# A change to a kernel

A Trainium2 kernel in Tile for eight cores. Each change is traced through the code before it is run; then its result is given, and at the end why.

## The inputs

From the reference program:

~~~python
D_MODEL = 1024
BATCH = 1
SEQ = 256
DEPTH = 2
N_A_LAYERS = max(1, DEPTH // 2)
N_B_LAYERS = DEPTH - N_A_LAYERS
D_RNN = D_MODEL
N_RG_BLOCKS = 8
RG_BW = D_RNN // N_RG_BLOCKS
CONV_WIDTH = 4
RG_C = 8.0
N_HEADS = 8
HEAD_DIM = 128
D_ATTN = N_HEADS * HEAD_DIM
MOBA_BLOCK = 256
MOBA_TOPK = 3
Q_CHUNK = 64
ROPE_THETA = 10000.0
EPS = 1e-6
NEG_INF = -1e30
kernel_name = "hawk_moba_yoco_hybrid"
_drawn_inputs = setup_float32
def setup_float32(seed: int = 0) -> dict:
    key = jax.random.key(0)
    ks = jax.random.split(key, 24)
    f32 = jnp.float32
    nA, nB = N_A_LAYERS, N_B_LAYERS
    def nrm(k, shape, scale):
        return jax.random.normal(k, shape, f32) * scale
    x = jax.random.normal(ks[0], (BATCH, SEQ, D_MODEL), f32)
    a_norm = 1.0 + nrm(ks[1], (nA, D_MODEL), 0.02)
    a_in_w = nrm(ks[2], (nA, D_MODEL, 2 * D_RNN), D_MODEL ** -0.5)
    a_conv_w = nrm(ks[3], (nA, CONV_WIDTH, D_RNN), CONV_WIDTH ** -0.5)
    a_conv_b = nrm(ks[4], (nA, D_RNN), 0.02)
    a_r_w = nrm(ks[5], (nA, N_RG_BLOCKS, RG_BW, RG_BW), RG_BW ** -0.5)
    a_r_b = nrm(ks[6], (nA, D_RNN), 0.02)
    a_i_w = nrm(ks[7], (nA, N_RG_BLOCKS, RG_BW, RG_BW), RG_BW ** -0.5)
    a_i_b = nrm(ks[8], (nA, D_RNN), 0.02)
    a_c = jax.random.uniform(ks[9], (nA, D_RNN), f32, 0.9, 0.999)
    a_base = a_c ** (1.0 / RG_C)
    a_lambda = jnp.log(a_base) - jnp.log1p(-a_base)
    a_out_w = nrm(ks[10], (nA, D_RNN, D_MODEL), D_RNN ** -0.5)
    kv_norm = 1.0 + nrm(ks[11], (D_MODEL,), 0.02)
    kv_w = nrm(ks[12], (D_MODEL, 2 * D_ATTN), D_MODEL ** -0.5)
    k_norm = 1.0 + nrm(ks[13], (HEAD_DIM,), 0.02)
    b_norm = 1.0 + nrm(ks[14], (nB, D_MODEL), 0.02)
    b_in_w = nrm(ks[15], (nB, D_MODEL, 2 * D_ATTN), D_MODEL ** -0.5)
    q_norm = 1.0 + nrm(ks[16], (nB, HEAD_DIM), 0.02)
    b_out_w = nrm(ks[17], (nB, D_ATTN, D_MODEL), D_ATTN ** -0.5)
    return {"x": x, "a_norm": a_norm, "a_in_w": a_in_w, "a_conv_w": a_conv_w, "a_conv_b": a_conv_b,
            "a_r_w": a_r_w, "a_r_b": a_r_b, "a_i_w": a_i_w, "a_i_b": a_i_b, "a_lambda": a_lambda,
            "a_out_w": a_out_w, "kv_norm": kv_norm, "kv_w": kv_w, "k_norm": k_norm,
            "b_norm": b_norm, "b_in_w": b_in_w, "q_norm": q_norm, "b_out_w": b_out_w}
def setup_float32(seed=0):
    import zlib
    import numpy as np
    out = dict(_drawn_inputs(seed))
    spreads = {}
    factors = {'a_norm': 6.02,
     'a_r_b': 8.0,
     'a_i_b': 8.0,
     'kv_norm': 8.0,
     'k_norm': 8.0,
     'b_norm': 8.0,
     'q_norm': 8.0}
    for name, (base, spread) in spreads.items():
        noise = np.random.default_rng([zlib.crc32(name.encode()), seed]).standard_normal(out[name].shape)
        drawn = base * np.exp(spread * noise) if base else spread * noise
        out[name] = __import__('jax').numpy.asarray(drawn.astype(out[name].dtype))
    for name, factor in factors.items():
        out[name] = (out[name] * factor).astype(out[name].dtype)
    return out
def setup_inputs():
    return {k: jnp.asarray(v).astype(jnp.bfloat16) for k, v in setup_float32(0).items()}
~~~

## The kernel

This version passes the check below.

~~~python
import math
import numpy as np
import concourse.bass as bass
from concourse import mybir
BF = mybir.dt.bfloat16
HF = mybir.dt.float16
F32 = mybir.dt.float32
AF = mybir.ActivationFunctionType
ALU = mybir.AluOpType
P = 128
EPS = 1e-6
NEG = -1e30
RG_C = 8.0
SYNC = mybir.DependencyInfo(mybir.DependencyClass.Sync, mybir.DependencyReason.DATA)
def input_shard_spec():
    c = ("core_a", "core_b", "hbm")
    return {
        "a_conv_w": (None, None, c),
        "a_conv_b": (None, c),
        "a_r_w": (None, c, None, None),
        "a_r_b": (None, c),
        "a_i_w": (None, c, None, None),
        "a_i_b": (None, c),
        "a_lambda": (None, c),
        "a_out_w": (None, None, c),
        "b_out_w": (None, None, c),
    }
def rope_table():
    half = 64
    inv = 10000.0 ** (-np.arange(half, dtype=np.float32) / np.float32(half))
    ang = inv[:, None].astype(np.float32) * np.arange(256, dtype=np.float32)[None, :]
    ang = np.concatenate([ang, ang], axis=0)
    return np.stack([np.cos(ang), np.sin(ang)], axis=1).astype(np.float32)
def kernel(tc, ins, outs):
    nc = tc.nc
    tab_d = nc.inline_tensor(rope_table(), name="rope_tab")
    with tc.tile_pool(name="sb", bufs=1) as sb, tc.tile_pool(
        name="ps", bufs=1, space=bass.MemoryType.PSUM
    ) as pp:
        with tc.manual_schedule():
            body(tc, nc, ins, outs[0], tab_d, sb, pp)
def body(tc, nc, ins, out, tab_d, sb, pp):
    def ps(bank, shape, dt=F32):
        return pp.tile(shape, dt, name="ps_" + bank, tag=bank)
    def st(shape, dt, name):
        return sb.tile(shape, dt, name=name)
    V, S, G, PE, SY = nc.vector, nc.scalar, nc.gpsimd, nc.tensor, nc.sync
    x = ins["x"]
    y = [st([P, P], HF, f"y{t}") for t in range(2)]
    yg = [st([P, 8, P], HF, f"yg{t}") for t in range(2)]
    x2b = [st([P, P], HF, f"x2b{t}") for t in range(2)]
    x2g = [st([P, 8, P], HF, f"x2g{t}") for t in range(2)]
    og = [st([P, P], HF, f"og{t}") for t in range(2)]
    ogg = [st([P, 8, P], HF, f"ogg{t}") for t in range(2)]
    ob = [st([P, P], BF, f"ob{t}") for t in range(2)]
    obg = [st([P, 8, P], BF, f"obg{t}") for t in range(2)]
    bufs = yg + x2g + ogg + obg
    xt = [st([P, 1024], BF, f"x{t}") for t in range(2)]
    wA = st([P, 2, 8, P], BF, "wA")
    prmA = st([8, P], BF, "prmA")
    prmB = st([8, P], BF, "prmB")
    prmC = st([18, P], BF, "prmC")
    rw = st([P, 2, P], BF, "rw")
    xc = st([P, 2, P], BF, "xc")
    wAo = st([P, 8, P], BF, "wAo")
    wBo = st([P, 8, P], BF, "wBo")
    W4r = st([P, 4, 8, P], BF, "W4r")
    W4 = st([P, 4, 8, P], HF, "W4")
    tab = st([P, 2, 256], F32, "tab")
    wa_src = ins["a_in_w"][0].rearrange("(k p) n -> p k n", p=P)
    kv_src = ins["kv_w"].rearrange("(k p) n -> p k n", p=P)
    b_src = ins["b_in_w"][0].rearrange("(k p) n -> p k n", p=P)
    ident = st([P, P], BF, "ident")
    mask = st([P, P], BF, "mask")
    rot = st([P, P], BF, "rot")
    idh = st([P, P], HF, "idh")
    ones = st([P, P], BF, "ones")
    onef = st([P, 1], F32, "onef")
    mhalf = st([P, 2], F32, "mhalf")
    epsb = st([P, 1], F32, "epsb")
    xbn = st([P, 4 + 256], HF, "xbn")
    wrm = st([P, 512], BF, "wrm")
    with tc.collective(
        replica_groups=[list(range(8))], shared_outs=[b[:] for b in bufs], sems=8
    ) as cc:
        def gather(i, dst, src):
            inc = cc.remote_dma_broadcast_einops(
                dst[:], src[:], remote_sem=cc.sems[i], repeat="R p f -> S p R f"
            )
            cc.wait_inc(cc.sems[i], inc, acquire=[dst[:]])
        SY.dma_start(xt[0][:], x[0, 0:P, :])
        S.preload_act_table_set("softplus")
        S.dma_start(prmA[:], ins["a_norm"][0].rearrange("(k p) -> k p", p=P))
        SY.dma_start(xt[1][:], x[0, P : 2 * P, :])
        SY.dma_start(prmB[0:4], ins["a_conv_w"][0])
        acol = S.partition_id() * P
        S.dma_start(wA[:, 0], wa_src[:, :, bass.ds(acol, P)])
        SY.dma_start(rw[:, 0], ins["a_r_w"][0, 0])
        SY.dma_start(rw[:, 1], ins["a_i_w"][0, 0])
        S.dma_start(wA[:, 1], wa_src[:, :, bass.ds(acol + 1024, P)])
        col = SY.partition_id() * P
        SY.dma_start(wAo[:], ins["a_out_w"][0].rearrange("(k p) n -> p k n", p=P))
        SY.dma_start(W4r[:, 0], kv_src[:, :, bass.ds(col, P)])
        SY.dma_start(W4r[:, 1], b_src[:, :, bass.ds(col, P)])
        SY.dma_start(xc[:], x[0].rearrange("(t p) d -> p t d", p=P)[:, :, bass.ds(col, P)])
        SY.dma_start(tab[:], tab_d[:, :, :])
        SY.dma_start(W4r[:, 2, 0:4], b_src[:, 0:4, bass.ds(col + 1024, P)])
        V.memset(ones[:], 1.0)
        V.memset(wrm[:], 0.0)
        V.memset(onef[:], 1.0)
        V.memset(mhalf[:], -0.5)
        V.memset(epsb[:], EPS)
        V.memset(xbn[:, 0:4], 0.0)
        G.memset(ident[:], 0.0)
        G.affine_select(
            ident[:], ident[:], pattern=[[-1, P]], base=0, channel_multiplier=1,
            compare_op=ALU.not_equal, fill=1.0,
        )
        for row, nm in ((4, "a_lambda"), (5, "a_r_b"), (6, "a_i_b"), (7, "a_conv_b")):
            G.dma_start(prmB[row : row + 1], ins[nm][:, :])
        wps = ps("h", [P, 512])
        def warm(n, w=512):
            for _ in range(n):
                PE.matmul(wps[:, 0:w], ones[:], wrm[:, 0:w], start=True, stop=True)
        warm(5)
        V.tensor_copy(idh[:], ident[:])
        an = st([P, 8], BF, "an")
        anf = st([P, 8], F32, "anf")
        xT = [st([P, 8, P], HF, f"xT{t}") for t in range(2)]
        ss = st([P, 2], F32, "ss")
        rs = st([P, 2], F32, "rs")
        dg = st([P, 2, P], HF, "dg")
        junk = st([P, 1024], BF, "junk")
        xp = [[ps("bcde"[2 * t + h], [P, 4, P], BF) for h in range(2)] for t in range(2)]
        for k in range(8):
            PE.transpose(xp[0][k // 4][:, k % 4], xt[0][:, k * P : (k + 1) * P], ident[:])
            if k == 1:
                anp = ps("a", [P, 8], BF)
                PE.transpose(anp[:], prmA[:], ident[0:8, 0:8])
        for k in range(8):
            PE.transpose(xp[1][k // 4][:, k % 4], xt[1][:, k * P : (k + 1) * P], ident[:])
        warm(2, 256)
        def evac(t, h):
            ks = slice(4 * h, 4 * h + 4)
            V.tensor_tensor(
                xT[t][:, ks], xp[t][h][:], an[:, ks].unsqueeze(2).to_broadcast([P, 4, P]), ALU.mult
            )
        def rstd(t):
            tt = slice(t, t + 1)
            V.tensor_scalar(ss[:, tt], ss[:, tt], 1.0 / 1024, EPS, ALU.mult, ALU.add)
            G.tensor_tensor(rs[:, tt], ss[:, tt], mhalf[:, tt], ALU.pow)
        V.tensor_copy(an[:], anp[:])
        V.tensor_copy(anf[:], anp[:])
        evac(0, 0)
        evac(0, 1)
        for t in range(2):
            S.activation(junk[:], xt[t][:], AF.Square, accum_out=ss[:, t : t + 1])
        rstd(0)
        evac(1, 0)
        rstd(1)
        V.tensor_scalar(dg[:, 0], ident[:], rs[:, 0:1], None, ALU.mult)
        V.tensor_tensor(
            xT[1][:, 4:6], xp[1][1][:, 0:2], an[:, 4:6].unsqueeze(2).to_broadcast([P, 2, P]), ALU.mult
        )
        for k in (6, 7):
            S.activation(xT[1][:, k], xp[1][1][:, k - 4], AF.Copy, scale=anf[:, k : k + 1])
        prB = ps("a", [P, 8], BF)
        prb = st([P, 8], F32, "prb")
        prh = st([P, 8], BF, "prh")
        rbc_ps = ps("f", [P, 2, P])
        xb_ps = ps("g", [P, 2, P])
        for k in range(8):
            PE.matmul(xb_ps[:, 0], wA[:, 0, k], xT[0][:, k], start=k == 0, stop=k == 7)
        PE.transpose(prB[:], prmB[:], ident[0:8, 0:8])
        PE.matmul(rbc_ps[:, 0], ones[:], dg[:, 0], start=True, stop=True)
        for k in range(8):
            PE.matmul(xb_ps[:, 1], wA[:, 0, k], xT[1][:, k], start=k == 0, stop=k == 7)
        V.tensor_copy(prh[:], prB[:])
        V.tensor_scalar(dg[:, 1], ident[:], rs[:, 1:2], None, ALU.mult)
        PE.matmul(rbc_ps[:, 1], ones[:], dg[:, 1], start=True, stop=True)
        V.tensor_copy(prb[:], prB[:])
        rwk = st([P, 3, 4, P], HF, "rwk")
        for k in range(4):
            V.tensor_scalar(rwk[:, 0, k], rw[:, 0], prb[:, k : k + 1], None, ALU.mult)
        rbc = st([P, 2, P], F32, "rbc")
        sp = st([P, 1], F32, "sp")
        S.copy(rbc[:], rbc_ps[:])
        S.activation(sp[:], prb[:, 4:5], AF.Softplus, scale=-1.0)
        S.preload_act_table_set("exp_and_others")
        V.tensor_tensor(
            xbn[:, 4:260].rearrange("p (t f) -> p t f", t=2), xb_ps[:], rbc[:], ALU.mult
        )
        for k in range(4):
            G.tensor_scalar(rwk[:, 2, k], ident[:], prb[:, k : k + 1], None, ALU.mult)
        ri_ps = ps("b", [P, 2, 256])
        gb_ps = ps("a", [P, 2])
        for g in range(2):
            PE.matmul(gb_ps[:, g : g + 1], rw[:, g], prh[:, 7:8], start=True, stop=True)
        for k in range(4):
            PE.matmul(ri_ps[:, 0], rwk[:, 0, k], xbn[:, 1 + k : 257 + k], start=k == 0, stop=k == 3)
        gb = st([P, 2], F32, "gb")
        sp4 = st([P, 1], F32, "sp4")
        V.tensor_tensor(gb[:], gb_ps[:], prb[:, 5:7], ALU.add)
        V.tensor_scalar(gb[:], gb[:], 0.5, None, ALU.mult)
        V.tensor_scalar(sp4[:], sp[:], RG_C / 2, None, ALU.mult)
        for k in range(4):
            V.tensor_scalar(rwk[:, 1, k], rw[:, 1], prb[:, k : k + 1], None, ALU.mult)
        ii_ps = ps("c", [P, 256])
        for k in range(4):
            PE.matmul(ii_ps[:], rwk[:, 1, k], xbn[:, 1 + k : 257 + k], start=k == 0, stop=k == 3)
        g_ps = ps("d", [P, 2, P])
        cv_ps = ps("e", [P, 256])
        for t in range(2):
            for k in range(8):
                PE.matmul(g_ps[:, t], wA[:, 1, k], xT[t][:, k], start=k == 0, stop=k == 7)
        for k in range(4):
            PE.matmul(cv_ps[:], rwk[:, 2, k], xbn[:, 1 + k : 257 + k], start=k == 0, stop=k == 3)
        for row, nm in ((0, "kv_norm"), (8, "b_norm")):
            src = ins[nm][:] if nm == "kv_norm" else ins[nm][0]
            G.dma_start(prmC[row : row + 8], src.rearrange("(k p) -> k p", p=P))
        G.dma_start(prmC[16:17], ins["k_norm"][:].unsqueeze(0))
        G.dma_start(prmC[17:18], ins["q_norm"][:, :])
        gn = st([P, 2, P], F32, "gn")
        tr = st([P, 256], F32, "tr")
        u = st([P, 256], F32, "u")
        a = st([P, 256], F32, "a")
        tl = st([P, 256], F32, "tl")
        w = st([P, 256], F32, "w")
        ti = st([P, 256], F32, "ti")
        tg = st([P, 2, P], F32, "tg")
        bt = st([P, 256], F32, "bt")
        hs = st([P, 256], F32, "hs")
        S.activation(tr[:], ri_ps[:, 0], AF.Tanh, bias=gb[:, 0:1], scale=0.5)
        V.tensor_scalar(u[:], tr[:], 1.0, sp4[:], ALU.add, ALU.mult)
        S.activation(ti[:], ii_ps[:], AF.Tanh, bias=gb[:, 1:2], scale=0.5)
        S.activation(a[:], u[:], AF.Exp, scale=-1.0)
        S.activation(tl[:], u[:], AF.Tanh)
        V.tensor_tensor(gn[:], g_ps[:], rbc[:], ALU.mult)
        S.activation(tg[:], gn[:], AF.Tanh, scale=0.5)
        S.preload_act_table_set("sqrt_and_others")
        V.tensor_tensor(w[:], a[:], a[:], ALU.mult)
        V.scalar_tensor_tensor(w[:], w[:], 1.0, tl[:], ALU.add, ALU.mult)
        for t in range(2):
            tt = slice(t * P, (t + 1) * P)
            S.activation(w[:, tt], w[:, tt], AF.Sqrt, scale=1.0 / 16)
        S.preload_act_table_set("natural_log_exp_and_others")
        V.tensor_scalar(bt[:], cv_ps[:], prb[:, 7:8], None, ALU.add)
        V.scalar_tensor_tensor(bt[:], ti[:], 1.0, bt[:], ALU.add, ALU.mult)
        V.scalar_tensor_tensor(gn[:], tg[:], 1.0, gn[:], ALU.add, ALU.mult)
        warm(12)
        prC = ps("a", [P, 18], BF)
        PE.transpose(prC[:], prmC[:], ident[0:18, 0:18])
        prc = st([P, 18], F32, "prc")
        V.tensor_copy(prc[:], prC[:])
        V.tensor_scalar(prc[:, 17:18], prc[:, 17:18], 1.0 / math.sqrt(P), None, ALU.mult)
        x2p = [ps("eg"[t], [P, P]) for t in range(2)]
        for t in range(2):
            PE.matmul(x2p[t][:], xc[:, t], ident[:], start=True, stop=False)
        warm(6)
        for t in range(2):
            tt = slice(t * P, (t + 1) * P)
            V.tensor_tensor(bt[:, tt], bt[:, tt], w[:, tt], ALU.mult)
            V.tensor_tensor_scan(
                hs[:, tt], a[:, tt], bt[:, tt],
                0.0 if t == 0 else hs[:, t * P - 1 : t * P], ALU.mult, ALU.add,
            )
            yi = V.tensor_tensor(y[t][:], hs[:, tt], gn[:, t], ALU.mult)
            gather(t, yg[t], y[t])
        d = SY.dma_start(W4r[:, 2, 4:8], b_src[:, 4:8, bass.ds(col + 1024, P)])
        tc.add_manual_dep(d.ins, yi.ins.name, SYNC, reason="send first")
        G.memset(mask[:], 0.0)
        G.affine_select(
            mask[:], mask[:], pattern=[[-1, P]], base=0, channel_multiplier=1,
            compare_op=ALU.is_ge, fill=NEG,
        )
        G.memset(rot[:], 0.0)
        G.affine_select(
            rot[:], rot[:], pattern=[[-1, P]], base=-64, channel_multiplier=1,
            compare_op=ALU.not_equal, fill=-1.0,
        )
        G.affine_select(
            rot[:], rot[:], pattern=[[-1, P]], base=64, channel_multiplier=1,
            compare_op=ALU.not_equal, fill=1.0,
        )
        def foldv(z, k, c0):
            V.tensor_scalar(W4[:, z, k], W4r[:, z, k], prc[:, c0 + k : c0 + k + 1], None, ALU.mult)
        def folds(z, k, c0):
            S.activation(W4[:, z, k], W4r[:, z, k], AF.Copy, scale=prc[:, c0 + k : c0 + k + 1])
        for k in range(8):
            foldv(0, k, 0)
        for k in range(8):
            folds(1, k, 8)
        for t in range(2):
            for k in range(8):
                PE.matmul(x2p[t][:], wAo[:, k], yg[t][:, k], start=False, stop=k == 7)
            if t == 0:
                warm(2)
            xi = S.copy(x2b[t][:], x2p[t][:])
            gather(2 + t, x2g[t], x2b[t])
        for k in range(8):
            foldv(2, k, 8)
        d = SY.dma_start(W4r[:, 3], kv_src[:, :, bass.ds(col + 1024, P)])
        tc.add_manual_dep(d.ins, xi.ins.name, SYNC, reason="send first")
        SY.dma_start(wBo[:], ins["b_out_w"][0].rearrange("(k p) n -> p k n", p=P))
        warm(4)
        def pair(shape, dt, nm):
            return [st(shape, dt, f"{nm}{t}") for t in range(2)]
        sq = pair([P, 8, P], HF, "sq")
        usq = pair([P, 2, P], BF, "usq")
        t1 = pair([P, 2, P], HF, "t1")
        t2 = pair([P, 2, P], HF, "t2")
        mes = pair([P, P], BF, "mes")
        rr = pair([P, 2, P], F32, "rr")
        rxb = pair([P, P], F32, "rxb")
        kqn = pair([P, 2, P], HF, "kqn")
        ve = pair([P, P], HF, "ve")
        gx = pair([P, P], F32, "gx")
        ge = pair([P, P], F32, "ge")
        gs = pair([P, P], F32, "gs")
        mx = pair([P, 1], F32, "mx")
        den = pair([P, 1], F32, "den")
        rd = pair([P, 1], F32, "rd")
        rx = pair([P, 1], F32, "rx")
        pr = pair([P, 2, P], HF, "pr")
        dp = pair([P, P], HF, "dp")
        pT = pair([P, 2, P], HF, "pT")
        kq = [ps("ba"[t], [P, 2, P]) for t in range(2)]
        ms, un, rp, gv, sc, pp_, op = ([None, None] for _ in range(7))
        def mm_kq(t, z):
            for k in range(8):
                PE.matmul(kq[t][:, z], W4[:, z, k], x2g[t][:, k], start=k == 0, stop=k == 7)
        def do_sq(t):
            V.tensor_tensor(sq[t][:], x2g[t][:], x2g[t][:], ALU.mult)
        def mm_ms(t):
            ms[t] = ps("ch"[t], [P, P + 1])
            for k in range(8):
                PE.matmul(ms[t][:, 0:P], ones[:], sq[t][:, k], start=k == 0, stop=k == 7)
        def do_mes(t):
            V.tensor_scalar(mes[t][:], ms[t][:, 0:P], EPS / 1024, EPS * EPS, ALU.mult, ALU.add)
        def do_usq(t):
            S.activation(usq[t][:], kq[t][:], AF.Square)
        def do_t(t, dst, c):
            for z in range(2):
                V.scalar_tensor_tensor(
                    dst[t][:, z], kq[t][:, z], prc[:, 16 + z : 17 + z],
                    tab[:, c, t * P : (t + 1) * P], ALU.mult, ALU.mult,
                )
        def mm_un(t):
            un[t] = ps("dc"[t], [P, 2, P])
            PE.matmul(un[t][:], ones[:], mes[t][:].unsqueeze(1).to_broadcast([P, 2, P]), start=True, stop=False)
            PE.matmul(un[t][:], ones[:], usq[t][:], start=False, stop=True)
        def do_rr(t):
            S.activation(rr[t][:], un[t][:], AF.Ln, scale=1.0 / P)
            S.activation(rr[t][:], rr[t][:], AF.Exp, scale=-0.5)
        def do_rx(t):
            S.activation(rxb[t][:], ms[t][:, 0:P], AF.Ln, scale=1.0 / 1024, bias=epsb[:])
            S.activation(rxb[t][:], rxb[t][:], AF.Exp, scale=-0.5)
        def mm_rp(t):
            rp[t] = ps("e", [P, 2, P])
            PE.matmul(rp[t][:], ident[:], t1[t][:], start=True, stop=False)
            PE.matmul(rp[t][:], rot[:], t2[t][:], start=False, stop=True)
        def do_kqn(t):
            V.tensor_tensor(kqn[t][:], rp[t][:], rr[t][:], ALU.mult)
        def mm_rx(t):
            PE.matmul(ms[t][:, P : P + 1], rxb[t][0:1, :], onef[0:1, :], start=True, stop=True)
        def mm_g(t):
            gv[t] = ps("fb"[t], [P, 2, P])
            for k in range(8):
                PE.matmul(gv[t][:, 0], W4[:, 2, k], x2g[t][:, k], start=k == 0, stop=k == 7)
        def mm_v(t):
            for k in range(8):
                PE.matmul(gv[t][:, 1], x2g[t][:, k], W4[:, 3, k], start=k == 0, stop=k == 7)
        def mm_sc(t):
            n = t + 1
            sc[t] = ps("gc"[t], [P, 2, P])
            PE.matmul(sc[t][:, t], ident[:], mask[:], start=True, stop=False)
            PE.matmul(sc[t][:, t], kqn[t][:, 1], kqn[t][:, 0], start=False, stop=True)
            if t:
                PE.matmul(sc[t][:, 0], kqn[t][:, 1], kqn[0][:, 0], start=True, stop=True)
        def do_mx(t):
            V.reduce_max(
                mx[t][:], sc[t][:, 0 : t + 1].rearrange("p j f -> p (j f)"),
                axis=mybir.AxisListType.X, negate=True,
            )
        def do_p(t):
            S.activation(
                pr[t][:, 0 : t + 1], sc[t][:, 0 : t + 1], AF.Exp, bias=mx[t][:], accum_out=den[t][:]
            )
        def do_dp(t):
            V.reciprocal(rd[t][:], den[t][:])
            V.tensor_scalar(dp[t][:], idh[:], rd[t][:], None, ALU.mult)
        def mm_pT(t):
            pp_[t] = ps("da"[t], [P, 2, P])
            for j in range(t + 1):
                PE.matmul(pp_[t][:, j], pr[t][:, j], dp[t][:], start=True, stop=True)
        def do_pT(t):
            V.tensor_copy(pT[t][:, 0 : t + 1], pp_[t][:, 0 : t + 1])
        def do_gx(t):
            V.tensor_tensor(gx[t][:], gv[t][:, 0], rxb[t][:], ALU.mult)
            V.tensor_scalar(ge[t][:], gx[t][:], -80.0, None, ALU.max)
        def do_ge(t):
            S.activation(ge[t][:], ge[t][:], AF.Exp, scale=-1.0)
            S.activation(ge[t][:], ge[t][:], AF.Ln, bias=1.0)
            S.activation(ge[t][:], ge[t][:], AF.Exp, scale=-1.0)
        def do_gs(t):
            V.tensor_tensor(gs[t][:], gx[t][:], ge[t][:], ALU.mult)
        def do_rxc(t):
            V.tensor_copy(rx[t][:], ms[t][:, P : P + 1])
        def do_ve(t):
            S.activation(ve[t][:], gv[t][:, 1], AF.Copy, scale=rx[t][:])
        def mm_pv(t):
            op[t] = ps("ge"[t], [P, P])
            for j in range(t + 1):
                PE.matmul(op[t][:], ve[j][:], pT[t][:, j], start=j == 0, stop=j == t)
        def do_og(t):
            V.tensor_tensor(og[t][:], op[t][:], gs[t][:], ALU.mult)
            gather(4 + t, ogg[t], og[t])
        do_sq(0)
        mm_kq(0, 0)
        mm_ms(0)
        mm_kq(0, 1)
        do_mes(0)
        do_usq(0)
        do_t(0, t1, 0)
        do_t(0, t2, 1)
        mm_kq(1, 0)
        mm_un(0)
        do_rr(0)
        mm_kq(1, 1)
        mm_rp(0)
        do_rx(0)
        do_sq(1)
        do_kqn(0)
        mm_ms(1)
        do_usq(1)
        mm_sc(0)
        mm_g(0)
        mm_rx(0)
        do_t(1, t1, 0)
        do_mx(0)
        do_rxc(0)
        do_p(0)
        do_mes(1)
        do_t(1, t2, 1)
        mm_un(1)
        do_rr(1)
        do_dp(0)
        mm_rp(1)
        mm_pT(0)
        do_rx(1)
        do_gx(0)
        do_ge(0)
        do_pT(0)
        for k in range(8):
            foldv(3, k, 0)
        do_kqn(1)
        mm_v(0)
        mm_sc(1)
        do_mx(1)
        do_p(1)
        do_gs(0)
        do_ve(0)
        mm_g(1)
        mm_v(1)
        mm_pv(0)
        do_og(0)
        mm_rx(1)
        do_dp(1)
        do_rxc(1)
        do_gx(1)
        do_ve(1)
        do_ge(1)
        mm_pT(1)
        do_pT(1)
        do_gs(1)
        mm_pv(1)
        do_og(1)
        fp = [ps("fb"[t], [P, P]) for t in range(2)]
        for t in range(2):
            PE.matmul(fp[t][:], x2b[t][:], idh[:], start=True, stop=False)
        for t in range(2):
            for k in range(8):
                PE.matmul(fp[t][:], ogg[t][:, k], wBo[:, k], start=False, stop=k == 7)
            S.copy(ob[t][:], fp[t][:])
            gather(6 + t, obg[t], ob[t])
        for t in range(2):
            SY.dma_start(
                out[0, t * P : (t + 1) * P, :], obg[t][:].rearrange("p k n -> p (k n)")
            )
~~~

## The check

Each version is built for the chip and then run in the instruction-level simulator with its race detector on. The run must end, and the outputs must be finite and agree with the reference within bounds. A version can fail by a data race, a semaphore race, a deadlock, NaN or inf, wrong values, a read of memory that it has not written, or a refusal by the build. The simulator fills memory that was never written with NaN and refuses most reads of bytes that still belong to an earlier tile. Tile gives a tile its slot at its first write; tiles of one tag take their slots in the order in which the code first writes them, while other ready work may be reordered; a deadlock over slots is found when the kernel is built. The race detector takes semaphore waits and drains, with what follows from them, as order. Queue order serves between TensorE's matmuls and transposes, except in the row-tile case below; on another engine it does not order a compute instruction's write after an earlier compute instruction's read, whatever the distance. It also counts as data races, when nothing orders them, two engines on one PSUM bank and 32-partition quadrant, reads included; two matmuls from different row tiles of one tiling mode into one bank and quadrant; and two Pool instructions in which different Q7 cores both read or both write the same 16 partitions, the cores being counted from each operand's start partition. A wait on an engine's compute instruction covers its earlier compute instructions. Most reads of SBUF or PSUM bytes last written under another tensor's name are refused, padding included.

## Change 1, to the kernel above

~~~diff
--- before.py
+++ after.py
@@ -30,7 +30,7 @@
     inv = 10000.0 ** (-np.arange(half, dtype=np.float32) / np.float32(half))
     ang = inv[:, None].astype(np.float32) * np.arange(256, dtype=np.float32)[None, :]
     ang = np.concatenate([ang, ang], axis=0)
-    return np.stack([np.cos(ang), np.sin(ang)], axis=1).astype(np.float32)
+    return np.stack([np.cos(ang), np.sin(ang)], axis=1).astype(np.float16)
 def kernel(tc, ins, outs):
     nc = tc.nc
     tab_d = nc.inline_tensor(rope_table(), name="rope_tab")
@@ -61,12 +61,11 @@
     prmB = st([8, P], BF, "prmB")
     prmC = st([18, P], BF, "prmC")
     rw = st([P, 2, P], BF, "rw")
-    xc = st([P, 2, P], BF, "xc")
     wAo = st([P, 8, P], BF, "wAo")
     wBo = st([P, 8, P], BF, "wBo")
     W4r = st([P, 4, 8, P], BF, "W4r")
     W4 = st([P, 4, 8, P], HF, "W4")
-    tab = st([P, 2, 256], F32, "tab")
+    tab = st([P, 2, 256], HF, "tab")
     wa_src = ins["a_in_w"][0].rearrange("(k p) n -> p k n", p=P)
     kv_src = ins["kv_w"].rearrange("(k p) n -> p k n", p=P)
     b_src = ins["b_in_w"][0].rearrange("(k p) n -> p k n", p=P)
@@ -78,8 +77,158 @@
     onef = st([P, 1], F32, "onef")
     mhalf = st([P, 2], F32, "mhalf")
     epsb = st([P, 1], F32, "epsb")
+    eps2 = st([P, 1], F32, "eps2")
     xbn = st([P, 4 + 256], HF, "xbn")
     wrm = st([P, 512], BF, "wrm")
+    SY.dma_start(xt[0][:, 0:512], x[0, 0:P, 0:512])
+    S.preload_act_table_set("softplus")
+    S.dma_start(prmA[:], ins["a_norm"][0].rearrange("(k p) -> k p", p=P))
+    SY.dma_start(xt[0][:, 512:1024], x[0, 0:P, 512:1024])
+    SY.dma_start(xt[1][:], x[0, P : 2 * P, :])
+    acol = S.partition_id() * P
+    S.dma_start(wA[:, 0], wa_src[:, :, bass.ds(acol, P)])
+    SY.dma_start(prmB[0:4], ins["a_conv_w"][0])
+    SY.dma_start(rw[:, 0], ins["a_r_w"][0, 0])
+    SY.dma_start(rw[:, 1], ins["a_i_w"][0, 0])
+    S.dma_start(wA[:, 1], wa_src[:, :, bass.ds(acol + 1024, P)])
+    col = SY.partition_id() * P
+    pcol = PE.partition_id() * P
+    SY.dma_start(prmC[0:8], ins["kv_norm"].rearrange("(k p) -> k p", p=P))
+    SY.dma_start(prmC[8:16], ins["b_norm"][0].rearrange("(k p) -> k p", p=P))
+    SY.dma_start(prmC[16:17], ins["k_norm"][:].unsqueeze(0))
+    SY.dma_start(prmC[17:18], ins["q_norm"][:, :])
+    SY.dma_start(W4r[:, 0], kv_src[:, :, bass.ds(col, P)])
+    SY.dma_start(tab[:], tab_d[:, :, :])
+    SY.dma_start(W4r[:, 1], b_src[:, :, bass.ds(col, P)])
+    SY.dma_start(wAo[:], ins["a_out_w"][0].rearrange("(k p) n -> p k n", p=P))
+    SY.dma_start(W4r[:, 2, 0:4], b_src[:, 0:4, bass.ds(col + 1024, P)])
+    V.memset(ones[:], 1.0)
+    V.memset(wrm[:], 0.0)
+    V.memset(onef[:], 1.0)
+    V.memset(mhalf[:], -0.5)
+    V.memset(epsb[:], EPS)
+    V.memset(eps2[:], EPS * EPS)
+    V.memset(xbn[:, 0:4], 0.0)
+    G.memset(ident[:], 0.0)
+    G.affine_select(
+        ident[:], ident[:], pattern=[[-1, P]], base=0, channel_multiplier=1,
+        compare_op=ALU.not_equal, fill=1.0,
+    )
+    for row, nm in ((4, "a_lambda"), (5, "a_r_b"), (6, "a_i_b"), (7, "a_conv_b")):
+        G.dma_start(prmB[row : row + 1], ins[nm][:, :])
+    G.memset(mask[:], 0.0)
+    G.affine_select(
+        mask[:], mask[:], pattern=[[-1, P]], base=0, channel_multiplier=1,
+        compare_op=ALU.is_ge, fill=NEG,
+    )
+    G.memset(rot[:], 0.0)
+    wps = ps("h", [P, 512])
+    def warm(n, w=512):
+        for _ in range(n):
+            PE.matmul(wps[:, 0:w], ones[:], wrm[:, 0:w], start=True, stop=True)
+    warm(4)
+    V.tensor_copy(idh[:], ident[:])
+    an = st([P, 8], BF, "an")
+    xT = [st([P, 8, P], HF, f"xT{t}") for t in range(2)]
+    ss = st([P, 2], F32, "ss")
+    rs = st([P, 2], F32, "rs")
+    dg = st([P, 2, P], HF, "dg")
+    junk = st([P, 1024], BF, "junk")
+    xp = [[ps("bcde"[2 * t + h], [P, 4, P], BF) for h in range(2)] for t in range(2)]
+    for k in range(8):
+        PE.transpose(xp[0][k // 4][:, k % 4], xt[0][:, k * P : (k + 1) * P], ident[:])
+        if k == 1:
+            anp = ps("a", [P, 8], BF)
+            PE.transpose(anp[:], prmA[:], ident[0:8, 0:8])
+    for k in range(8):
+        PE.transpose(xp[1][k // 4][:, k % 4], xt[1][:, k * P : (k + 1) * P], ident[:])
+    prB = ps("a", [P, 8], BF)
+    PE.transpose(prB[:], prmB[:], ident[0:8, 0:8])
+    warm(2)
+    def evac(t, h):
+        ks = slice(4 * h, 4 * h + 4)
+        V.tensor_tensor(
+            xT[t][:, ks], xp[t][h][:], an[:, ks].unsqueeze(2).to_broadcast([P, 4, P]), ALU.mult
+        )
+    def rstd(t):
+        tt = slice(t, t + 1)
+        V.tensor_scalar(ss[:, tt], ss[:, tt], 1.0 / 1024, EPS, ALU.mult, ALU.add)
+        G.tensor_tensor(rs[:, tt], ss[:, tt], mhalf[:, tt], ALU.pow)
+    prb = st([P, 8], F32, "prb")
+    prh = st([P, 8], BF, "prh")
+    rwk = st([P, 3, 4, P], HF, "rwk")
+    V.tensor_copy(an[:], anp[:])
+    evac(0, 0)
+    evac(0, 1)
+    for t in range(2):
+        S.activation(junk[:], xt[t][:], AF.Square, accum_out=ss[:, t : t + 1])
+    rstd(0)
+    evac(1, 0)
+    V.tensor_copy(prb[:], prB[:])
+    V.tensor_copy(prh[:], prB[:])
+    rstd(1)
+    for k in range(2):
+        G.tensor_scalar(rwk[:, 2, k], ident[:], prb[:, k : k + 1], None, ALU.mult)
+    evac(1, 1)
+    for t in range(2):
+        V.tensor_scalar(dg[:, t], ident[:], rs[:, t : t + 1], None, ALU.mult)
+    sp = st([P, 1], F32, "sp")
+    S.activation(sp[:], prb[:, 4:5], AF.Softplus, scale=-1.0)
+    S.preload_act_table_set("exp_and_others")
+    rbc_ps = ps("f", [P, 2, P])
+    xb_ps = ps("g", [P, 2, P])
+    for k in range(8):
+        PE.matmul(xb_ps[:, 0], wA[:, 0, k], xT[0][:, k], start=k == 0, stop=k == 7)
+    for t in range(2):
+        PE.matmul(rbc_ps[:, t], ones[:], dg[:, t], start=True, stop=True)
+    for k in range(8):
+        PE.matmul(xb_ps[:, 1], wA[:, 0, k], xT[1][:, k], start=k == 0, stop=k == 7)
+    for k in range(4):
+        V.tensor_scalar(rwk[:, 0, k], rw[:, 0], prb[:, k : k + 1], None, ALU.mult)
+    rbc = st([P, 2, P], F32, "rbc")
+    S.copy(rbc[:], rbc_ps[:])
+    V.tensor_tensor(
+        xbn[:, 4:260].rearrange("p (t f) -> p t f", t=2), xb_ps[:], rbc[:], ALU.mult
+    )
+    for k in range(2, 4):
+        G.tensor_scalar(rwk[:, 2, k], ident[:], prb[:, k : k + 1], None, ALU.mult)
+    ri_ps = ps("b", [P, 2, 256])
+    gb_ps = ps("a", [P, 2])
+    for g in range(2):
+        PE.matmul(gb_ps[:, g : g + 1], rw[:, g], prh[:, 7:8], start=True, stop=True)
+    warm(1)
+    prC = ps("d", [P, 18], BF)
+    PE.transpose(prC[:], prmC[:], ident[0:18, 0:18])
+    for k in range(4):
+        PE.matmul(ri_ps[:, 0], rwk[:, 0, k], xbn[:, 1 + k : 257 + k], start=k == 0, stop=k == 3)
+    gb = st([P, 2], F32, "gb")
+    sp4 = st([P, 1], F32, "sp4")
+    V.tensor_tensor(gb[:], gb_ps[:], prb[:, 5:7], ALU.add)
+    V.tensor_scalar(gb[:], gb[:], 0.5, None, ALU.mult)
+    V.tensor_scalar(sp4[:], sp[:], RG_C / 2, None, ALU.mult)
+    for k in range(4):
+        V.tensor_scalar(rwk[:, 1, k], rw[:, 1], prb[:, k : k + 1], None, ALU.mult)
+    ii_ps = ps("c", [P, 256])
+    for k in range(4):
+        PE.matmul(ii_ps[:], rwk[:, 1, k], xbn[:, 1 + k : 257 + k], start=k == 0, stop=k == 3)
+    prc = st([P, 18], F32, "prc")
+    V.tensor_copy(prc[:], prC[:])
+    V.tensor_scalar(prc[:, 17:18], prc[:, 17:18], 1.0 / math.sqrt(P), None, ALU.mult)
+    g_ps = ps("d", [P, 2, P])
+    cv_ps = ps("e", [P, 256])
+    for t in range(2):
+        for k in range(8):
+            PE.matmul(g_ps[:, t], wA[:, 1, k], xT[t][:, k], start=k == 0, stop=k == 7)
+    for k in range(4):
+        PE.matmul(cv_ps[:], rwk[:, 2, k], xbn[:, 1 + k : 257 + k], start=k == 0, stop=k == 3)
+    G.affine_select(
+        rot[:], rot[:], pattern=[[-1, P]], base=-64, channel_multiplier=1,
+        compare_op=ALU.not_equal, fill=-1.0,
+    )
+    G.affine_select(
+        rot[:], rot[:], pattern=[[-1, P]], base=64, channel_multiplier=1,
+        compare_op=ALU.not_equal, fill=1.0,
+    )
     with tc.collective(
         replica_groups=[list(range(8))], shared_outs=[b[:] for b in bufs], sems=8
     ) as cc:
@@ -88,138 +237,6 @@
                 dst[:], src[:], remote_sem=cc.sems[i], repeat="R p f -> S p R f"
             )
             cc.wait_inc(cc.sems[i], inc, acquire=[dst[:]])
-        SY.dma_start(xt[0][:], x[0, 0:P, :])
-        S.preload_act_table_set("softplus")
-        S.dma_start(prmA[:], ins["a_norm"][0].rearrange("(k p) -> k p", p=P))
-        SY.dma_start(xt[1][:], x[0, P : 2 * P, :])
-        SY.dma_start(prmB[0:4], ins["a_conv_w"][0])
-        acol = S.partition_id() * P
-        S.dma_start(wA[:, 0], wa_src[:, :, bass.ds(acol, P)])
-        SY.dma_start(rw[:, 0], ins["a_r_w"][0, 0])
-        SY.dma_start(rw[:, 1], ins["a_i_w"][0, 0])
-        S.dma_start(wA[:, 1], wa_src[:, :, bass.ds(acol + 1024, P)])
-        col = SY.partition_id() * P
-        SY.dma_start(wAo[:], ins["a_out_w"][0].rearrange("(k p) n -> p k n", p=P))
-        SY.dma_start(W4r[:, 0], kv_src[:, :, bass.ds(col, P)])
-        SY.dma_start(W4r[:, 1], b_src[:, :, bass.ds(col, P)])
-        SY.dma_start(xc[:], x[0].rearrange("(t p) d -> p t d", p=P)[:, :, bass.ds(col, P)])
-        SY.dma_start(tab[:], tab_d[:, :, :])
-        SY.dma_start(W4r[:, 2, 0:4], b_src[:, 0:4, bass.ds(col + 1024, P)])
-        V.memset(ones[:], 1.0)
-        V.memset(wrm[:], 0.0)
-        V.memset(onef[:], 1.0)
-        V.memset(mhalf[:], -0.5)
-        V.memset(epsb[:], EPS)
-        V.memset(xbn[:, 0:4], 0.0)
-        G.memset(ident[:], 0.0)
-        G.affine_select(
-            ident[:], ident[:], pattern=[[-1, P]], base=0, channel_multiplier=1,
-            compare_op=ALU.not_equal, fill=1.0,
-        )
-        for row, nm in ((4, "a_lambda"), (5, "a_r_b"), (6, "a_i_b"), (7, "a_conv_b")):
-            G.dma_start(prmB[row : row + 1], ins[nm][:, :])
-        wps = ps("h", [P, 512])
-        def warm(n, w=512):
-            for _ in range(n):
-                PE.matmul(wps[:, 0:w], ones[:], wrm[:, 0:w], start=True, stop=True)
-        warm(5)
-        V.tensor_copy(idh[:], ident[:])
-        an = st([P, 8], BF, "an")
-        anf = st([P, 8], F32, "anf")
-        xT = [st([P, 8, P], HF, f"xT{t}") for t in range(2)]
-        ss = st([P, 2], F32, "ss")
-        rs = st([P, 2], F32, "rs")
-        dg = st([P, 2, P], HF, "dg")
-        junk = st([P, 1024], BF, "junk")
-        xp = [[ps("bcde"[2 * t + h], [P, 4, P], BF) for h in range(2)] for t in range(2)]
-        for k in range(8):
-            PE.transpose(xp[0][k // 4][:, k % 4], xt[0][:, k * P : (k + 1) * P], ident[:])
-            if k == 1:
-                anp = ps("a", [P, 8], BF)
-                PE.transpose(anp[:], prmA[:], ident[0:8, 0:8])
-        for k in range(8):
-            PE.transpose(xp[1][k // 4][:, k % 4], xt[1][:, k * P : (k + 1) * P], ident[:])
-        warm(2, 256)
-        def evac(t, h):
-            ks = slice(4 * h, 4 * h + 4)
-            V.tensor_tensor(
-                xT[t][:, ks], xp[t][h][:], an[:, ks].unsqueeze(2).to_broadcast([P, 4, P]), ALU.mult
-            )
-        def rstd(t):
-            tt = slice(t, t + 1)
-            V.tensor_scalar(ss[:, tt], ss[:, tt], 1.0 / 1024, EPS, ALU.mult, ALU.add)
-            G.tensor_tensor(rs[:, tt], ss[:, tt], mhalf[:, tt], ALU.pow)
-        V.tensor_copy(an[:], anp[:])
-        V.tensor_copy(anf[:], anp[:])
-        evac(0, 0)
-        evac(0, 1)
-        for t in range(2):
-            S.activation(junk[:], xt[t][:], AF.Square, accum_out=ss[:, t : t + 1])
-        rstd(0)
-        evac(1, 0)
-        rstd(1)
-        V.tensor_scalar(dg[:, 0], ident[:], rs[:, 0:1], None, ALU.mult)
-        V.tensor_tensor(
-            xT[1][:, 4:6], xp[1][1][:, 0:2], an[:, 4:6].unsqueeze(2).to_broadcast([P, 2, P]), ALU.mult
-        )
-        for k in (6, 7):
-            S.activation(xT[1][:, k], xp[1][1][:, k - 4], AF.Copy, scale=anf[:, k : k + 1])
-        prB = ps("a", [P, 8], BF)
-        prb = st([P, 8], F32, "prb")
-        prh = st([P, 8], BF, "prh")
-        rbc_ps = ps("f", [P, 2, P])
-        xb_ps = ps("g", [P, 2, P])
-        for k in range(8):
-            PE.matmul(xb_ps[:, 0], wA[:, 0, k], xT[0][:, k], start=k == 0, stop=k == 7)
-        PE.transpose(prB[:], prmB[:], ident[0:8, 0:8])
-        PE.matmul(rbc_ps[:, 0], ones[:], dg[:, 0], start=True, stop=True)
-        for k in range(8):
-            PE.matmul(xb_ps[:, 1], wA[:, 0, k], xT[1][:, k], start=k == 0, stop=k == 7)
-        V.tensor_copy(prh[:], prB[:])
-        V.tensor_scalar(dg[:, 1], ident[:], rs[:, 1:2], None, ALU.mult)
-        PE.matmul(rbc_ps[:, 1], ones[:], dg[:, 1], start=True, stop=True)
-        V.tensor_copy(prb[:], prB[:])
-        rwk = st([P, 3, 4, P], HF, "rwk")
-        for k in range(4):
-            V.tensor_scalar(rwk[:, 0, k], rw[:, 0], prb[:, k : k + 1], None, ALU.mult)
-        rbc = st([P, 2, P], F32, "rbc")
-        sp = st([P, 1], F32, "sp")
-        S.copy(rbc[:], rbc_ps[:])
-        S.activation(sp[:], prb[:, 4:5], AF.Softplus, scale=-1.0)
-        S.preload_act_table_set("exp_and_others")
-        V.tensor_tensor(
-            xbn[:, 4:260].rearrange("p (t f) -> p t f", t=2), xb_ps[:], rbc[:], ALU.mult
-        )
-        for k in range(4):
-            G.tensor_scalar(rwk[:, 2, k], ident[:], prb[:, k : k + 1], None, ALU.mult)
-        ri_ps = ps("b", [P, 2, 256])
-        gb_ps = ps("a", [P, 2])
-        for g in range(2):
-            PE.matmul(gb_ps[:, g : g + 1], rw[:, g], prh[:, 7:8], start=True, stop=True)
-        for k in range(4):
-            PE.matmul(ri_ps[:, 0], rwk[:, 0, k], xbn[:, 1 + k : 257 + k], start=k == 0, stop=k == 3)
-        gb = st([P, 2], F32, "gb")
-        sp4 = st([P, 1], F32, "sp4")
-        V.tensor_tensor(gb[:], gb_ps[:], prb[:, 5:7], ALU.add)
-        V.tensor_scalar(gb[:], gb[:], 0.5, None, ALU.mult)
-        V.tensor_scalar(sp4[:], sp[:], RG_C / 2, None, ALU.mult)
-        for k in range(4):
-            V.tensor_scalar(rwk[:, 1, k], rw[:, 1], prb[:, k : k + 1], None, ALU.mult)
-        ii_ps = ps("c", [P, 256])
-        for k in range(4):
-            PE.matmul(ii_ps[:], rwk[:, 1, k], xbn[:, 1 + k : 257 + k], start=k == 0, stop=k == 3)
-        g_ps = ps("d", [P, 2, P])
-        cv_ps = ps("e", [P, 256])
-        for t in range(2):
-            for k in range(8):
-                PE.matmul(g_ps[:, t], wA[:, 1, k], xT[t][:, k], start=k == 0, stop=k == 7)
-        for k in range(4):
-            PE.matmul(cv_ps[:], rwk[:, 2, k], xbn[:, 1 + k : 257 + k], start=k == 0, stop=k == 3)
-        for row, nm in ((0, "kv_norm"), (8, "b_norm")):
-            src = ins[nm][:] if nm == "kv_norm" else ins[nm][0]
-            G.dma_start(prmC[row : row + 8], src.rearrange("(k p) -> k p", p=P))
-        G.dma_start(prmC[16:17], ins["k_norm"][:].unsqueeze(0))
-        G.dma_start(prmC[17:18], ins["q_norm"][:, :])
         gn = st([P, 2, P], F32, "gn")
         tr = st([P, 256], F32, "tr")
         u = st([P, 256], F32, "u")
@@ -247,16 +264,19 @@
         V.tensor_scalar(bt[:], cv_ps[:], prb[:, 7:8], None, ALU.add)
         V.scalar_tensor_tensor(bt[:], ti[:], 1.0, bt[:], ALU.add, ALU.mult)
         V.scalar_tensor_tensor(gn[:], tg[:], 1.0, gn[:], ALU.add, ALU.mult)
-        warm(12)
-        prC = ps("a", [P, 18], BF)
-        PE.transpose(prC[:], prmC[:], ident[0:18, 0:18])
-        prc = st([P, 18], F32, "prc")
-        V.tensor_copy(prc[:], prC[:])
-        V.tensor_scalar(prc[:, 17:18], prc[:, 17:18], 1.0 / math.sqrt(P), None, ALU.mult)
+        def foldv(z, k, c0):
+            V.tensor_scalar(W4[:, z, k], W4r[:, z, k], prc[:, c0 + k : c0 + k + 1], None, ALU.mult)
+        def foldg(z, k, c0):
+            G.tensor_scalar(W4[:, z, k], W4r[:, z, k], prc[:, c0 + k : c0 + k + 1], None, ALU.mult)
+        def folds(z, k, c0):
+            S.activation(W4[:, z, k], W4r[:, z, k], AF.Copy, scale=prc[:, c0 + k : c0 + k + 1])
+        for k in range(4):
+            foldg(0, k, 0)
+        warm(8)
         x2p = [ps("eg"[t], [P, P]) for t in range(2)]
         for t in range(2):
-            PE.matmul(x2p[t][:], xc[:, t], ident[:], start=True, stop=False)
-        warm(6)
+            PE.matmul(x2p[t][:], xt[t][:, bass.ds(pcol, P)], ident[:], start=True, stop=False)
+        warm(8)
         for t in range(2):
             tt = slice(t * P, (t + 1) * P)
             V.tensor_tensor(bt[:, tt], bt[:, tt], w[:, tt], ALU.mult)
@@ -268,28 +288,17 @@
             gather(t, yg[t], y[t])
         d = SY.dma_start(W4r[:, 2, 4:8], b_src[:, 4:8, bass.ds(col + 1024, P)])
         tc.add_manual_dep(d.ins, yi.ins.name, SYNC, reason="send first")
-        G.memset(mask[:], 0.0)
-        G.affine_select(
-            mask[:], mask[:], pattern=[[-1, P]], base=0, channel_multiplier=1,
-            compare_op=ALU.is_ge, fill=NEG,
-        )
-        G.memset(rot[:], 0.0)
-        G.affine_select(
-            rot[:], rot[:], pattern=[[-1, P]], base=-64, channel_multiplier=1,
-            compare_op=ALU.not_equal, fill=-1.0,
-        )
-        G.affine_select(
-            rot[:], rot[:], pattern=[[-1, P]], base=64, channel_multiplier=1,
-            compare_op=ALU.not_equal, fill=1.0,
-        )
-        def foldv(z, k, c0):
-            V.tensor_scalar(W4[:, z, k], W4r[:, z, k], prc[:, c0 + k : c0 + k + 1], None, ALU.mult)
-        def folds(z, k, c0):
-            S.activation(W4[:, z, k], W4r[:, z, k], AF.Copy, scale=prc[:, c0 + k : c0 + k + 1])
-        for k in range(8):
+        CG = st([P, 2, 256], F32, "CG")
+        SG = st([P, 2, 256], F32, "SG")
+        for z in range(2):
+            for T, c in ((CG, 0), (SG, 1)):
+                S.activation(T[:, z], tab[:, c], AF.Copy, scale=prc[:, 16 + z : 17 + z])
+        for k in range(4, 8):
             foldv(0, k, 0)
         for k in range(8):
-            folds(1, k, 8)
+            foldv(1, k, 8)
+        for k in range(4):
+            foldv(2, k, 8)
         for t in range(2):
             for k in range(8):
                 PE.matmul(x2p[t][:], wAo[:, k], yg[t][:, k], start=False, stop=k == 7)
@@ -297,8 +306,6 @@
                 warm(2)
             xi = S.copy(x2b[t][:], x2p[t][:])
             gather(2 + t, x2g[t], x2b[t])
-        for k in range(8):
-            foldv(2, k, 8)
         d = SY.dma_start(W4r[:, 3], kv_src[:, :, bass.ds(col + 1024, P)])
         tc.add_manual_dep(d.ins, xi.ins.name, SYNC, reason="send first")
         SY.dma_start(wBo[:], ins["b_out_w"][0].rearrange("(k p) n -> p k n", p=P))
@@ -332,23 +339,19 @@
         def do_sq(t):
             V.tensor_tensor(sq[t][:], x2g[t][:], x2g[t][:], ALU.mult)
         def mm_ms(t):
-            ms[t] = ps("ch"[t], [P, P + 1])
+            ms[t] = ps("ch"[t], [P, P])
             for k in range(8):
                 PE.matmul(ms[t][:, 0:P], ones[:], sq[t][:, k], start=k == 0, stop=k == 7)
         def do_mes(t):
-            V.tensor_scalar(mes[t][:], ms[t][:, 0:P], EPS / 1024, EPS * EPS, ALU.mult, ALU.add)
+            S.activation(mes[t][:], ms[t][:, 0:P], AF.Identity, scale=EPS / 1024, bias=eps2[:])
         def do_usq(t):
             S.activation(usq[t][:], kq[t][:], AF.Square)
-        def do_t(t, dst, c):
-            for z in range(2):
-                V.scalar_tensor_tensor(
-                    dst[t][:, z], kq[t][:, z], prc[:, 16 + z : 17 + z],
-                    tab[:, c, t * P : (t + 1) * P], ALU.mult, ALU.mult,
-                )
+        def do_t(t, dst, T):
+            V.tensor_tensor(dst[t][:], kq[t][:], T[:, :, t * P : (t + 1) * P], ALU.mult)
         def mm_un(t):
             un[t] = ps("dc"[t], [P, 2, P])
-            PE.matmul(un[t][:], ones[:], mes[t][:].unsqueeze(1).to_broadcast([P, 2, P]), start=True, stop=False)
-            PE.matmul(un[t][:], ones[:], usq[t][:], start=False, stop=True)
+            PE.matmul(un[t][:], ones[:], usq[t][:], start=True, stop=False)
+            PE.matmul(un[t][:], ones[:], mes[t][:].unsqueeze(1).to_broadcast([P, 2, P]), start=False, stop=True)
         def do_rr(t):
             S.activation(rr[t][:], un[t][:], AF.Ln, scale=1.0 / P)
             S.activation(rr[t][:], rr[t][:], AF.Exp, scale=-0.5)
@@ -362,9 +365,9 @@
         def do_kqn(t):
             V.tensor_tensor(kqn[t][:], rp[t][:], rr[t][:], ALU.mult)
         def mm_rx(t):
-            PE.matmul(ms[t][:, P : P + 1], rxb[t][0:1, :], onef[0:1, :], start=True, stop=True)
+            PE.matmul(gv[t][:, 2, 0:1], rxb[t][0:1, :], onef[0:1, :], start=True, stop=True)
         def mm_g(t):
-            gv[t] = ps("fb"[t], [P, 2, P])
+            gv[t] = ps("fb"[t], [P, 3, P])
             for k in range(8):
                 PE.matmul(gv[t][:, 0], W4[:, 2, k], x2g[t][:, k], start=k == 0, stop=k == 7)
         def mm_v(t):
@@ -397,15 +400,15 @@
             V.tensor_copy(pT[t][:, 0 : t + 1], pp_[t][:, 0 : t + 1])
         def do_gx(t):
             V.tensor_tensor(gx[t][:], gv[t][:, 0], rxb[t][:], ALU.mult)
-            V.tensor_scalar(ge[t][:], gx[t][:], -80.0, None, ALU.max)
+            G.tensor_scalar(ge[t][:], gx[t][:], -80.0, None, ALU.max)
         def do_ge(t):
             S.activation(ge[t][:], ge[t][:], AF.Exp, scale=-1.0)
             S.activation(ge[t][:], ge[t][:], AF.Ln, bias=1.0)
             S.activation(ge[t][:], ge[t][:], AF.Exp, scale=-1.0)
         def do_gs(t):
-            V.tensor_tensor(gs[t][:], gx[t][:], ge[t][:], ALU.mult)
+            G.tensor_tensor(gs[t][:], gx[t][:], ge[t][:], ALU.mult)
         def do_rxc(t):
-            V.tensor_copy(rx[t][:], ms[t][:, P : P + 1])
+            V.tensor_copy(rx[t][:], gv[t][:, 2, 0:1])
         def do_ve(t):
             S.activation(ve[t][:], gv[t][:, 1], AF.Copy, scale=rx[t][:])
         def mm_pv(t):
@@ -417,57 +420,60 @@
             gather(4 + t, ogg[t], og[t])
         do_sq(0)
         mm_kq(0, 0)
+        mm_kq(0, 1)
         mm_ms(0)
-        mm_kq(0, 1)
+        do_usq(0)
+        do_sq(1)
         do_mes(0)
-        do_usq(0)
-        do_t(0, t1, 0)
-        do_t(0, t2, 1)
+        do_t(0, t1, CG)
+        do_t(0, t2, SG)
         mm_kq(1, 0)
         mm_un(0)
         do_rr(0)
+        mm_rp(0)
         mm_kq(1, 1)
-        mm_rp(0)
+        mm_ms(1)
+        for k in range(4, 8):
+            foldv(2, k, 8)
+        do_usq(1)
+        do_kqn(0)
+        do_mes(1)
         do_rx(0)
-        do_sq(1)
-        do_kqn(0)
-        mm_ms(1)
-        do_usq(1)
         mm_sc(0)
+        mm_un(1)
+        do_t(1, t1, CG)
+        do_mx(0)
+        do_t(1, t2, SG)
         mm_g(0)
         mm_rx(0)
-        do_t(1, t1, 0)
-        do_mx(0)
+        mm_rp(1)
+        do_p(0)
+        do_rr(1)
+        do_gx(0)
         do_rxc(0)
-        do_p(0)
-        do_mes(1)
-        do_t(1, t2, 1)
-        mm_un(1)
-        do_rr(1)
         do_dp(0)
-        mm_rp(1)
+        do_rx(1)
         mm_pT(0)
-        do_rx(1)
-        do_gx(0)
+        do_kqn(1)
         do_ge(0)
+        mm_sc(1)
+        mm_g(1)
+        mm_rx(1)
         do_pT(0)
         for k in range(8):
             foldv(3, k, 0)
-        do_kqn(1)
+            if k == 3:
+                do_mx(1)
+        do_gs(0)
         mm_v(0)
-        mm_sc(1)
-        do_mx(1)
         do_p(1)
-        do_gs(0)
         do_ve(0)
-        mm_g(1)
-        mm_v(1)
+        do_gx(1)
+        do_rxc(1)
         mm_pv(0)
         do_og(0)
-        mm_rx(1)
+        mm_v(1)
         do_dp(1)
-        do_rxc(1)
-        do_gx(1)
         do_ve(1)
         do_ge(1)
         mm_pT(1)
~~~

### Trace

1. The diff by hunk.
 - The rope table and `tab` go from fp32 to fp16. `xc` is removed and `eps2` [P,1] is new.
 - The prologue (loads, memsets, transposes, gate matmuls) moves in front of `tc.collective`. `xt[0]` loads in halves, `pcol` is a PE register, and `prmC` loads go on SY.
 - `prB` (tag "a") is transposed before `anp` is copied out. `prC` moves from tag "a" to "d". `xT[1]` chunks 4 to 7 now come from `evac(1, 1)`, and `anf` is gone.
 - `foldg` on Pool is new, `warm` counts change, and `x2p` seeds from `xt[t][:, bass.ds(pcol, P)]`.
 - `CG`/`SG` are new. W4 folds move from S to V, and W4[2] is split 4+4.
 - `ms` becomes [P,P] and `gv` [P,3,P]. `mm_rx` goes into `gv[t][:, 2, 0:1]`, `do_mes` moves to S, and the `mm_un` order swaps.
 - `ge` max and `gs` move to Pool, and the attention sequence is reordered.

2. Tag "a" first: does `PE.transpose(prB[:], ...)` lock the slot? Its slot frees only after the reader `V.tensor_copy(an[:], anp[:])`, which is written later in the code. That copy needs `anp`, filled by PE at k == 1, ahead of the `prB` transpose. On V it is preceded by memsets and `tensor_copy(idh, ident)`, none of which needs `prB`. The dependency runs PE(anp) → V(an) → PE(prB) → V(prb). `evac(0,0)`, `evac(0,1)` and `evac(1,0)` lie between the V copies and need only transposes in front of `prB`. No cycle exists, though PE stalls. The remaining `xp[1]` transposes also precede `prB`, so nothing V needs is behind it.

3. The rest of "a": `gb_ps` waits for the `prb` and `prh` copies, both written earlier. `kq[1]` follows the `gb` add, and `pp_[1]` follows `do_usq(1)` and both `do_t(1)` calls. That chain is in order.

4. Tag "d": `xp[1][0]` is read by `evac(1, 0)`, then `prC` is written, read by `V.tensor_copy(prc[:], prC[:])`, then `g_ps`. The `prc` copy on V sits behind `rwk[:, 1]`, which needs `rw` and `prb` only, and behind the `gb` ops, whose matmuls precede `prC` on PE. The `ri_ps` matmuls sit between, fed by V's earlier `xbn`. Closed. `prmC` has rows 0:8, 8:16, 16 and 17 written before the 18-row transpose reads.

5. The early `xb_ps[:, 1]` needs all of `xT[1]`: `evac(1, 0)` and `evac(1, 1)` cover chunks 0..3 and 4..7. `an` is written first, and no reader of `anf` remains. `dg` for both t follows both `rstd` calls. The Pool queue has pow(0), pow(1), then `rwk[:, 2, 0..1]`, with `prb` written before them in code; k = 2, 3 come later. All four are written before `cv_ps`.

6. The dynamic stationary operand: `xt[t]` is [128 tokens, 1024], and the slice at pcol = 128·core gives [128,128]; 128 columns of bf16 keep element alignment, and 7·128+128 = 1024 stays inside. Dim 0 is still the partition dimension. The product with `ident` gives [columns, tokens], what `xc[:, t]` gave. `xt` is never rewritten, so only reads overlap. Whether the PE queue's `partition_id` has any quirk is not visible; S and SY use the same call.

7. Moving code out of the collective: `xt`, `W4r`, `prc` and `xT` are none of the `shared_outs`; `yg`, `x2g`, `ogg` and `obg` are touched only inside. `gather` and its `wait_inc` are unchanged, with indices 0,1 / 2,3 / 4,5 / 6,7 once each. No increment is added or shared.

8. Folds: W4[0] k 0..3 by Pool and 4..7 by V; W4[1] 0..7 by V; W4[2] 0..3 early and 4..7 before `mm_g(0)`; W4[3] 0..7 before `mm_v(0)`. Sources: `W4r[:, 2, 0:4]` is loaded in the prologue and 4:8 in the DMA after `yi`, ahead of the second fold. Every chunk is written once. Pool operands are all SBUF and start at partition 0, so each core keeps its own 16 partitions.

9. `CG`/`SG`: S writes [P,256] per z from `tab` with scale `prc[:, 16 + z]`, after `prc[:, 17]` was scaled by V. `do_t` multiplies [P,2,P] of PSUM by `T[:, :, t*P:(t+1)*P]`, one PSUM input, legal for VectorE by the Trainium skill's PSUM page. The fp16 table rounds cos and sin by at most 2^-11 relative, comparable with the existing fp16 `t1`, `t2`. With norms multiplied by 8, logits have a spread near 64, so added errors are around hundredths. Not a wrong value of the size bf16 inputs already allow.

10. `do_mes` on S: scale EPS/1024, bias `eps2` = EPS², which V has memset. Same formula as before. In `mm_un` usq now starts and mes ends the group; the sum is the same.

11. `gv` is 3·128·4 = 1536 bytes, one bank. Could `mm_rx` with start=True destroy a partial sum? The PSUM page says the flag clears the bank's bits, not its data. On PE the order is `mm_g` (closed at k = 7), `mm_rx`, then `mm_v` opening with its own start. No group is open. `mm_rx` has K = 1 at row 0 beside K = 128: not two different row tiles of one tiling mode, so queue order serves. `do_gx` and `do_rxc` read the bank before `mm_v(t)`, in code order for both t, and Tile serializes same-bank pairs. Column 0 of slice 2 is written before `do_rxc` reads it; its other columns are never read.

12. Later slots in the new order. "c": `ms[0]` readers `do_mes(0)` and `do_rx(0)` precede `mm_un(1)`; `un[1]` reader `do_rr(1)` precedes `mm_sc(1)`. "h": the last `warm` precedes `mm_ms(1)`. "d": `do_rr(0)` precedes `mm_pT(0)`. "e": `do_kqn(0)` precedes `mm_rp(1)`, and `do_kqn(1)` precedes `mm_pv(1)`. "b": `do_t(0)` and `do_usq(0)` precede `mm_g(1)`. "g": `do_mx(0)` and `do_p(0)` precede `mm_pv(0)`. "f": `do_gx(0)`, `do_rxc(0)`, `do_ve(0)` precede `fp[0]`. Each reader comes earlier in code.

13. Cross-engine waits: `rxb[0]` comes from `do_rx(0)` before `mm_rx(0)`, and `rxb[1]` from `do_rx(1)` before `mm_rx(1)`. `do_sq(1)` now stalls V for `x2g[1]` ahead of `do_t(0)`. That gather depends on S's `x2b[1]` and PE's second `x2p` group, both before the attention code on every core. No core's send of `x2b[1]` waits on the stalled V work.

14. Pool `ge` and `gs` read `gx` and `ge` in SBUF. `do_ge(t)` follows the Pool max, and `do_gs(t)` follows `do_ge(t)`. `gx` is not rewritten.

15. Weighing: no certain fault was found. The riskiest new access is `prB` on tag "a" before the `anp` copies, closed because `V.tensor_copy(an[:], anp[:])` depends on nothing behind `prB`. Next comes the PE-register slice of `xt`, closed by its bounds. The forecast is a pass, with residual doubt over the build and slots.

Verdict before the run: it passes the check (chance of passing: 77 in 100).

### Result

The version passed the check.

## Why change 1 passed

A near version deadlocked:

~~~text
concourse.bass_interp.DeadlockException: Deadlock detected!
Tile ps_c_565 (needed by I-566, InstMatmult from kernel.py::353) is waiting for a slot of tag 'c' of pool 'ps' (bufs=1); all of that tag's slots are held by ps_c_506.
If the tiles on a line above must be live at the same time, raise bufs= for their tag or give some of them another tag.
Core 0, ins I-567, InstMatmult from kernel.py::354 deadlocked waiting for instruction I-566, InstMatmult from kernel.py::353 to start in instruction I-567
Core 0, ins I-572, InstMatmult from kernel.py::372 deadlocked waiting for instruction I-567, InstMatmult from kernel.py::354 to start in instruction I-572
[cut]
~~~

From that version to this one:

~~~diff
--- before.py
+++ after.py
@@ -340,5 +340,5 @@
             V.tensor_tensor(sq[t][:], x2g[t][:], x2g[t][:], ALU.mult)
         def mm_ms(t):
-            ms[t] = ps("ch"[t], [P, P + 1])
+            ms[t] = ps("ch"[t], [P, P])
             for k in range(8):
                 PE.matmul(ms[t][:, 0:P], ones[:], sq[t][:, k], start=k == 0, stop=k == 7)
@@ -366,7 +366,7 @@
             V.tensor_tensor(kqn[t][:], rp[t][:], rr[t][:], ALU.mult)
         def mm_rx(t):
-            PE.matmul(ms[t][:, P : P + 1], rxb[t][0:1, :], onef[0:1, :], start=True, stop=True)
+            PE.matmul(gv[t][:, 2, 0:1], rxb[t][0:1, :], onef[0:1, :], start=True, stop=True)
         def mm_g(t):
-            gv[t] = ps("fb"[t], [P, 2, P])
+            gv[t] = ps("fb"[t], [P, 3, P])
             for k in range(8):
                 PE.matmul(gv[t][:, 0], W4[:, 2, k], x2g[t][:, k], start=k == 0, stop=k == 7)
@@ -409,5 +409,5 @@
             G.tensor_tensor(gs[t][:], gx[t][:], ge[t][:], ALU.mult)
         def do_rxc(t):
-            V.tensor_copy(rx[t][:], ms[t][:, P : P + 1])
+            V.tensor_copy(rx[t][:], gv[t][:, 2, 0:1])
         def do_ve(t):
             S.activation(ve[t][:], gv[t][:, 1], AF.Copy, scale=rx[t][:])
~~~

The place most easily broken is tag "c" with its one buffer. `ms[0]` and `un[1]` share it (`"ch"[0]`, `"dc"[1]`), and the reordered sequence calls `mm_un(1)` before `mm_rx(0)` and `do_rxc(0)`. This version puts the reciprocal-norm column elsewhere: `PE.matmul(gv[t][:, 2, 0:1], ...)` and `V.tensor_copy(rx[t][:], gv[t][:, 2, 0:1])`. The last users of `ms[0]` are then `do_mes(0)` and `do_rx(0)`, both ahead of `mm_un(1)`, so the slot is released. `mm_g(0)` opens `gv[0]` just before `mm_rx(0)` writes it, and [P, 3, P] in fp32 is 1536 bytes, within a bank.

The near version kept the column in `ms[t][:, P : P + 1]`. Then `ms[0]` stays held until `do_rxc(0)`, which needs `mm_rx(0)`, which stands behind `mm_un(1)` on the TensorE queue; `mm_un(1)` waits for the slot. The message says as much: a tile of tag 'c' needed by I-566 waits while ps_c_506 holds it, and I-567, then I-572, wait behind. By the line numbers of the diff above, 353 and 354 are the two matmuls of `mm_un`, and 372 is the matmul of `mm_g`. Of the tiles of `mm_un` only `un[1]` has tag 'c', so I-566 and I-567 are `mm_un(1)`; I-572, behind them, is in `mm_g(0)`, and the holder ps_c_506, the tile of tag 'c' before `un[1]`, is `ms[0]`.

The deciding rule, one buffer per tag with queued work in written order, comes from the code and the message. The earlier passing kernel also used `ms`, but there `mm_rx(0)` and `do_rxc(0)` preceded `mm_un(1)`.

The trace in hindsight. The forecast was right. Step 12 decided it: "`ms[0]` readers `do_mes(0)` and `do_rx(0)` precede `mm_un(1)`" names every reader here, where the near version had one more, `do_rxc(0)`, behind `mm_un(1)`, and step 11 placed the column in a bank with no open group. Step 15 ranked `prB` on tag "a" as the riskiest access; the near run shows that tag "c" was the tighter place.



The result settles, for the build and simulator, the doubts left open: the register-offset slice of `xt` with `PE.partition_id()` in step 6, and the fp16 table in step 9, whose error size was an estimate. No chip run of this version is shown.

To carry over. When a reordering moves a tile's allocation ahead of code that still reads the tile holding the same single-buffer tag, list the holder's last readers and check that none depends on work queued behind the new tile's first write.
